# A change to a kernel

A Trainium2 kernel in raw Bass. Each change is traced through the code before it is run; then its result is given, and at the end why.

## The inputs

From the reference program:

~~~python
D_MODEL = 1024
BATCH = 1
SEQ = 256
DEPTH = 2
CHUNK = 64
N_MIXERS = 2
N_CONV_LAYERS = (DEPTH + 1) // 2
N_MLA_LAYERS = DEPTH // 2
D_FF = 2816
FFN_RES_WEIGHT = 0.5
CONV_WIDTH = 31
N_HEADS = 8
QK_NOPE = 128
QK_ROPE = 64
V_HEAD = 128
Q_LORA = 512
KV_LORA = 256
ROPE_THETA = 10000.0
Q_BLOCK = 128
RMS_EPS = 1e-6
POS_OFFSET_MAX = 65536
DEPTH_2 = 1
GRID_W = 64
CTX_LEN = 256
HG_HEADS = 4
HG_DK = 128
HG_DV = 128
HG_KEY = HG_HEADS * HG_DK
HG_VAL = HG_HEADS * HG_DV
HG_CHUNK = 64
ATT_HEADS = 8
ATT_KV_HEADS = 2
ATT_HEAD_DIM = 64
ATT_GROUPS = ATT_HEADS // ATT_KV_HEADS
ATT_Q = ATT_HEADS * ATT_HEAD_DIM
ATT_KV = ATT_KV_HEADS * ATT_HEAD_DIM
ROPE_AXIS_DIM = ATT_HEAD_DIM // 2
N_EXPERTS = 16
EC_CAPACITY_FACTOR = 2
EXPERT_FF = 1024
IN_SPLITS = (HG_KEY, HG_KEY, HG_KEY, HG_VAL, HG_VAL, ATT_Q, ATT_KV, ATT_KV, D_MODEL, D_MODEL)
IN_COLS = 3 * HG_KEY + 2 * HG_VAL + ATT_Q + 2 * ATT_KV + 2 * D_MODEL
N_MOD = 6
NORM_EPS = 1e-6
_drawn_inputs = setup_inputs
def setup_inputs(seed=0):
    out = dict(first_inputs(seed))
    for name, value in second_inputs(seed + 1).items():
        if name != "x":
            out[name + "_2"] = value
    return out
def setup_inputs(seed=0):
    import zlib
    import numpy as np
    out = dict(_drawn_inputs(seed))
    spreads = {}
    factors = {'ffn_norm1': 4.048,
     'mix_norm': 3.57,
     'ffn_norm2': 4.658,
     'conv_norm': 3.602,
     'mla_q_norm': 8.0,
     'mla_kv_norm': 8.0,
     'ctx_2': 4.542,
     'b_mod_2': 3.941,
     'norm2_g_2': 3.02,
     'hg_norm_g_2': 4.694,
     'q_norm_g_2': 8.0,
     'k_norm_g_2': 8.0}
    for name, (base, spread) in spreads.items():
        noise = np.random.default_rng([zlib.crc32(name.encode()), seed]).standard_normal(out[name].shape)
        drawn = base * np.exp(spread * noise) if base else spread * noise
        out[name] = __import__('jax').numpy.asarray(drawn.astype(out[name].dtype))
    for name, factor in factors.items():
        out[name] = (out[name] * factor).astype(out[name].dtype)
    return out
~~~

## The kernel

This version passes the check below. Parts that the changes do not touch are left out, as marked.

~~~python
from contextlib import ExitStack
import numpy as np
import concourse.bass as bass
from concourse import mybir
F32 = mybir.dt.float32
F32R = mybir.dt.float32r
I32 = mybir.dt.int32
U8 = mybir.dt.uint8
BF16 = mybir.dt.bfloat16
ALU = mybir.AluOpType
ACT = mybir.ActivationFunctionType
AX_X = mybir.AxisListType.X
P = 128
D = 1024
KD = D // P
T = 256
TT = T // P
# ... lines 18 to 21 left out
FF_CHUNK = 256
FF_STEPS = FF // FF_CHUNK
CONV_W = 31
# ... lines 25 to 33 left out
EXPERTS, CAP, EFF = 16, 32, 1024
LEVELS = [64, 32, 16, 8, 4, 2, 1]
ROUND_WIDE, ROUND_DIAG = len(LEVELS), len(LEVELS) + 1
ROUNDS = len(LEVELS) + 2
STREAM = [("ffn0", 33), ("pw1", 8), ("mod", 24), ("pw2", 4), ("ffn1", 33), ("ffn2", 33), ("mla_a", 4), ("uq", 4),
          ("ukv", 2), ("mla_o", 4), ("ffn3", 33), ("w_in", 21), ("branch", 4), ("w_out", 4), ("experts", 12 * EXPERTS)]
FIRST = {}
_at = 0
for _name, _n in STREAM:
    FIRST[_name] = _at
    _at += _n
SPLIT = ("ffn0", "pw1", "pw2", "ffn1", "ffn2", "ffn3")
# ... lines 46 to 49 left out
        for _s in range(_n):
            HALF[FIRST[_name] + _s] = 2 * len(HALF)
X_PIECES = {"ffn0": 4, "pw1": 2, "pw2": 2, "ffn1": 4, "ffn2": 4, "ffn3": 4}
X_BEFORE = {name: sum(list(X_PIECES.values())[:i]) for i, name in enumerate(X_PIECES)}
# ... lines 54 to 63 stand in the diff
ROWS_B = {"c_2": 0, "c_ctx_2": 8, "b_mod_2": 16, "norm1_g_2": 64, "norm2_g_2": 72, "hg_lb_logits_2": 80,
          "hg_norm_g_2": 96, "final_norm_g_2": 100}
N_ROWS_B = 108
CONST = {}
def constant_table():
    p = np.arange(P)
    parts = {
        "ident": np.eye(P),
# ... lines 72 to 74 left out
    def rotation(half):
        m = np.zeros((P, P))
        for col in range(P):
            if col % (2 * half) < half:
                m[col + half, col] = -1.0
            else:
                m[col - half, col] = 1.0
# ... lines 82 to 84 left out
    rows = np.repeat(np.arange(T // 64, dtype=np.float32), 64)
# ... lines 86 to 89 left out
    ang = np.where((d // axis_dim == 0)[:, None], rows[None, :], cols[None, :]).astype(np.float32)
# ... lines 91 to 115 left out
def build(nc, x, positions, ffn_norm1, ffn1_w1, ffn1_w3, ffn1_w2, mix_norm, ffn_norm2, ffn2_w1, ffn2_w3, ffn2_w2,
# ... lines 117 to 120 left out
    vectors_a = {"ffn_norm1": ffn_norm1, "mix_norm": mix_norm, "ffn_norm2": ffn_norm2, "conv_norm": conv_norm,
                 "mla_q_norm": mla_q_norm, "mla_kv_norm": mla_kv_norm, "final_norm": final_norm}
    vectors_b = {"c_2": c_2, "c_ctx_2": c_ctx_2, "b_mod_2": b_mod_2, "norm1_g_2": norm1_g_2, "norm2_g_2": norm2_g_2,
                 "hg_lb_logits_2": hg_lb_logits_2, "hg_norm_g_2": hg_norm_g_2, "final_norm_g_2": final_norm_g_2}
    def as_rows(a):
        names = " ".join("abc"[:len(a.shape)])
        flat = a if len(a.shape) == 1 else a.rearrange(f"{names} -> ({names})")
        return flat.rearrange("(r f) -> r f", f=P)
    with ExitStack() as ctx:
        def sb(name, shape, dt=F32):
            return ctx.enter_context(nc.sbuf_tensor(name, shape, dt))
        sems = {}
        def sem(name):
            if name not in sems:
                sems[name] = ctx.enter_context(nc.semaphore(name))
            return sems[name]
        ps = ctx.enter_context(nc.psum_tensor("banks", [P, 8, 512], F32))
        def banks(first, n):
            return ps[:, first:first + n, :].rearrange("p b c -> p (b c)")
# ... lines 140 to 144 left out
        rstd = sb("rstd", [P, 2 * T])
        consts = sb("consts", [P, CONSTANTS.shape[1]])
        mask = sb("mask", [P, len(LEVELS) + 1, P], U8)
        vec_a = sb("vec_a", [P, N_ROWS_A])
        vec_b = sb("vec_b", [P, N_ROWS_B])
        qk_gain = sb("qk_gain", [P, 2])
# ... lines 151 to 153 left out
        tok = sb("tok", [P, TT, D])
# ... lines 155 to 157 left out
        router = sb("router", [P, KD, EXPERTS])
        pos_i = sb("pos_i", [P, T], I32)
# ... lines 160 to 172 left out
        x_split = split_tensor("x_split", [P, 2, KD, T], LOW + HALF_BUFS * SLOT)
        hid_split = split_tensor("hid_split", [P, 2, 2, 2, T], LOW + HALF_BUFS * SLOT + 2 * KD * T)
        def const(name, rows=P):
            a, b = CONST[name]
            return consts[0:rows, a:b]
        ident, ones = const("ident"), const("ones")
# ... lines 179 to 192 left out
        rows_a, rows_b, rows_dw = r0.take(P, rows=N_ROWS_A), r0.take(P, rows=N_ROWS_B), r0.take(D, rows=CONV_W)
        mask_in = r0.take(len(LEVELS) + 1, P).bitcast(I32)
        r1 = Region()
        PAD = CONV_W - 1
        conv_in, conv_acc, glu_sig = r1.take(KD, PAD + T), r1.take(KD, T), r1.take(2, 2 * T)
# ... lines 198 to 255 left out
        def wait_free(sp, n, more=0):
            if n >= SLOTS:
                sp.wait_ge(slot_free, n - SLOTS + 1 + more)
        def wait_full(pe, n, more=0):
            pe.wait_ge(slot_full[n % SLOTS], 16 * (n // SLOTS + 1) + more)
        def wait_done(eng, n, more=0):
            if n in HALF:
                eng.wait_ge(half_done, HALF[n] + 2 + more)
            else:
                eng.wait_ge(slot_free, n + 1 + more)
# ... lines 266 to 286 left out
        def _(sp):
            def load(n, src, view, more=0):
                wait_free(sp, n, more)
                sp.dma_start(view, src).then_inc(slot_full[n % SLOTS], 16)
            def cols(n, w, first, width, k_tiles):
                load(n, w.rearrange("(k p) c -> p k c", p=P)[:, :, first:first + width],
# ... lines 293 to 298 stand in the diff
                def up(n, w, c, more):
                    wait_free(sp, n, more)
                    src = w.rearrange("(k p) (s c) -> s p k c", p=P, c=FF_CHUNK)[bass.ds(c, 1)]
                    sp.dma_start(slot(n).rearrange("p (k c) -> p k c", k=KD),
                                 src.rearrange("o p k c -> p (o k) c")).then_inc(slot_full[n % SLOTS], 16)
                def down(n, c, more):
                    wait_free(sp, n, more)
                    src = w2.rearrange("(s k p) c -> s p k c", p=P, k=2)[bass.ds(c, 1)]
                    sp.dma_start(slot(n).rearrange("p (k c) -> p k c", k=2),
# ... lines 308 to 313 stand in the diff
                    up(n, w1, c + 1, 0)
                    up(n + 1, w3, c + 1, 0)
                    down(n + 2, c, 0)
                with sp.Fori(0, (FF_STEPS - 1 - first) // 2) as i:
                    for j in range(first, first + 2):
# ... lines 319 to 324 left out
            for j in range(KD):
                cols(FIRST["pw1"] + j, conv_w_pw1[0], D * (j % 2) + 256 * (j // 2), 256, KD)
            for c in range(12):
                for half in range(2):
                    n = FIRST["mod"] + 2 * c + half
                    load(n, w_mod_2[0].rearrange("(k p) c -> p k c", p=P)[:, 4 * half:4 * half + 4, 512 * c:512 * c + 512],
                         slot(n).rearrange("p (k c) -> p k c", k=4))
            for j in range(4):
                cols(FIRST["pw2"] + j, conv_w_pw2[0], 256 * j, 256, KD)
# ... lines 334 to 354 left out
            def expert_slot(s, e, more=None):
                n = FIRST["experts"] + 12 * e + s
                view = slot(n).rearrange("p (k c) -> p k c", k=2)
                src = exp_tiles[s][e] if more is None else exp_tiles[s][e:][bass.ds(more, 1)].rearrange("o p k c -> p (o k) c")
                sp.dma_start(view, src).then_inc(slot_full[n % SLOTS], 16)
            for s in range(SLOTS):
                wait_free(sp, FIRST["experts"] + s)
                expert_slot(s, 0)
            sp.wait_ge(sem("merged_ready"), 1)
# ... lines 364 to 366 left out
            for s in range(SLOTS):
                sp.wait_ge(slot_free, FIRST["experts"] + s + 1)
                expert_slot(s, 1)
            with sp.Fori(0, EXPERTS - 2) as i:
                for s in range(12):
                    e, s = (1, s + 6) if s < 6 else (2, s - 6)
                    wait_free(sp, FIRST["experts"] + 12 * e + s, 12 * i)
                    expert_slot(s, e, i)
            for s in range(SLOTS, 12):
                wait_free(sp, FIRST["experts"] + 12 * (EXPERTS - 1) + s)
                expert_slot(s, EXPERTS - 1)
            for t in range(TT):
                sp.wait_ge(sem("rows_out"), 2 * t + 2)
                sp.dma_start(out[0].rearrange("(t p) d -> t p d", p=P)[t], tok[:, t, :]).then_inc(sem("stored"), 16)
            sp.wait_ge(sem("stored"), 16 * TT)
        @block.tensor
        def _(pe):
            mm = pe.matmul
            def done(ins):
                ins.then_inc(slot_free, 1)
# ... lines 387 to 398 left out
            pe.wait_ge(sem("consts_in"), 16)
            pe.wait_ge(sem("x_in"), 16)
            for k in range(KD):
# ... lines 402 to 414 stand in the diff
            x_in = xn[:, :, T:2 * T]
            def ffn(f):
                n0 = FIRST[f"ffn{f}"]
                steps = FF_STEPS * f
                def up(n, bank, more, first=False):
                    for o in range(2):
                        wait_split(n, o, more)
                        for k in range(KD):
                            if first and o == 0 and k % 2 == 0:
# ... lines 424 to 436 left out
                up(n0, 4, 0, first=True)
                sum_squares(f"ffn{f}", KD, T, 7)
                if f > 0:
                    pe.wait_ge(sem("h_updated"), 4 * UPDATES[f])
                for b in range(4):
                    mm(banks(b, 1), zero_w[:, 0:P], zero_w[:, :], start=True, stop=False, skip_group_check=True)
                up(n0 + 1, 6, 0)
                pe.wait_ge(sem("rstd_ready"), NORM[f"ffn{f}"])
# ... lines 445 to 459 left out
            def square_product(name, n_slots, src, bank0=0, k_tiles=KD, half_cols=256):
                for j in range(n_slots):
                    n = FIRST[name] + j
                    wait_full(pe, n)
                    per = half_cols // P
                    for o in range(per):
                        tile = j * per + o
                        for k in range(k_tiles):
                            last = mm(ps[:, bank0 + tile // 2, (tile % 2) * T:(tile % 2) * T + T],
                                      slot(n)[:, k * half_cols + o * P:k * half_cols + o * P + P], src[:, k, :],
                                      start=(k == 0), stop=(k == k_tiles - 1))
# ... lines 471 to 484 stand in the diff
                if j >= 4 and j % 2 == 0:
                    pe.wait_ge(sem("glu_ready"), j // 2 - 1)
                split_product(n, j % 4)
# ... lines 488 to 494 left out
            def tap(q):
# ... lines 496 to 500 left out
                mm(ps[:, 7, c:c + T], diag[:, q % DIAGS, :], conv_in[:, j, w:w + T], start=(w == 0),
                   stop=(w == CONV_W - 1)).then_inc(sem("diag_used"), 1)
            pe.wait_ge(sem("cond_ready"), 1)
            for c in range(12):
                if c >= 2:
                    pe.wait_ge(sem("mod_copied"), c - 1)
                for half in range(2):
                    n = FIRST["mod"] + 2 * c + half
                    wait_full(pe, n)
                    for j in range(4):
                        last = mm(ps[32 * j:32 * j + 32, 5 + c % 2, :], cond_pad[:, 4 * half + j, :],
                                  slot(n)[:, 512 * j:512 * j + 512], start=(half == 0), stop=(half == 1))
# ... lines 513 to 518 left out
            pe.wait_ge(sem("ctx_in"), 16)
            for k in range(KD):
                for t in range(TT):
                    last = pe.transpose(ps[:, k // 2, (k % 2) * T + t * P:(k % 2) * T + t * P + P],
                                        tok[:, t, k * P:k * P + P], ident)
            last.then_inc(sem("ctx_turned"), 1)
# ... lines 525 to 531 stand in the diff
            ffn(1)
            ffn(2)
            sum_squares("mla", KD, T, 4)
            pe.wait_ge(sem("xn_ready"), XN["mla"])
            for j in range(4):
                n = FIRST["mla_a"] + j
                wait_full(pe, n)
                for o in range(2):
                    for k in range(KD):
                        if j < 3:
                            last = mm(ps[:, j, o * T:o * T + T], slot(n)[:, k * 256 + o * P:k * 256 + o * P + P],
                                      x_in[:, k, :], start=(k == 0), stop=(k == KD - 1))
                        else:
                            last = mm(ps[64 * o:64 * o + 64, j, 0:T], slot(n)[:, k * ROPE:k * ROPE + ROPE],
                                      x_in[:, k, :], start=(k == 0), stop=(k == KD - 1))
                done(last)
            sum_squares("mla_q", 4, T, 4)
            sum_squares("mla_kv", 2, T, 7, 4)
            pe.wait_ge(sem("xn_ready"), XN["mla_kv"])
# ... lines 551 to 786 left out
            pe.wait_ge(sem("router_in"), 16)
# ... lines 788 to 822 left out
            def expert(more, e, take, first=False, final=False):
# ... lines 824 to 833 left out
                pe.wait_ge(sem("x_exp_taken"), 2 if first else 2 + KD)
# ... lines 835 to 851 left out
                for d in range(KD):
                    half = d // 4
# ... lines 854 to 857 left out
            def take_first(s):
                if s < SLOTS:
                    wait_full(pe, FIRST["experts"] + s)
                    return slot(FIRST["experts"] + s)
# ... lines 862 to 873 left out
            expert(0, 0, take_first, first=True)
            def take_later(s, more, e):
                n = FIRST["experts"] + 12 * e + s
# ... lines 877 to 881 left out
            sum_squares("final2", KD, T, 4)
            pe.wait_ge(sem("xn_ready"), XN["final2"])
            for t in range(TT):
                for k in range(KD):
                    last = pe.transpose(ps[:, 2 * t + k // 4, (k % 4) * P:(k % 4) * P + P], x_in[:, k, t * P:t * P + P], ident)
                    if k % 4 == 3:
                        last.then_inc(sem("out_turned"), 1)
# ... lines 889 to 915 stand in the diff
                act.wait_ge(sem("log_ready"), NORM[m])
                fn(rstd[:, region:region + n], std[:, region:region + n], ACT.Exp, scale=-0.5
                   ).then_inc(sem("rstd_ready"), 1)
            x_in = xn[:, :, T:2 * T]
            def split_hi(n, o, columns=True, more_halves=0, more_full=0):
# ... lines 921 to 927 left out
                fn(half_part(n, o, 0), half_slot(n, o, columns), ACT.Copy).then_inc(sem("half_hi"), 1)
# ... lines 929 to 931 left out
            def x_hi(norm):
                for g in range(2):
                    if g == 0:
                        act.wait_ge(sem("xn_half"), XN_HALF[norm])
                    else:
                        act.wait_ge(sem("xn_ready"), XN[norm])
                    fn(x_split[:, 0, 4 * g:4 * g + 4, :], x_in[:, 4 * g:4 * g + 4, :], ACT.Copy).then_inc(sem("x_hi"), 1)
            def ffn(f, gain):
# ... lines 940 to 942 left out
                for k in range(KD):
                    if k % 2 == 0 and f > 0:
                        act.wait_ge(sem("h_updated"), 4 * (UPDATES[f] - 1) + k // 2 + 1)
                    ins = fn(x_split[:, 0, k, :], h[:, k, :], ACT.Copy, scale=gain[:, k:k + 1])
                    if k % 2 == 1:
                        ins.then_inc(sem("x_hi"), 1)
                split_hi(n0 + 1, 0)
                square(h[:, :, :], 0, T)
# ... lines 951 to 955 left out
                def hidden_hi(c, more):
                    act.wait_ge(sem("hidden_ready"), steps + c + 1 + more)
                    fn(hid_split[:, c % 2, 0, :, :], hidden[:, c % 2, :, :], ACT.Copy).then_inc(sem("hid_hi"), 1)
# ... lines 959 to 970 left out
            def gains(name, layer):
                return vec_a[:, ROWS_A[name] + KD * layer:ROWS_A[name] + KD * layer + KD]
            def shift(m, c, half):
                act.wait_ge(sem("xn_ready"), XN[m])
                for k in range(KD):
# ... lines 976 to 986 stand in the diff
            act.wait_ge(sem("vectors_ready"), 1)
            fn(cond_pad[:, :, 0:2], vec_b[:, 0:2 * KD].rearrange("p (c k) -> p k c", c=2), ACT.Silu
               ).then_inc(sem("cond_ready"), 1)
            for i in range(KD // 2):
                if i < KD // 2 - 1:
                    split_hi_slot(FIRST["pw1"] + 2 * i + 2)
                    split_hi_slot(FIRST["pw1"] + 2 * i + 3)
                wait_done(act, FIRST["pw1"] + 2 * i + 1)
# ... lines 995 to 998 left out
            for c in range(12):
                for q in range(len(taps) * c // 12, len(taps) * (c + 1) // 12):
# ... lines 1001 to 1003 left out
                    fn(diag[:, q % DIAGS, :], ident, ACT.Copy, scale=w_dw[:, j, w:w + 1]).then_inc(sem("diag_ready"), 1)
# ... lines 1005 to 1007 left out
                fn(mod_rows[:, c % 2, :], ps[:, 5 + c % 2, :], ACT.Copy).then_inc(sem("mod_copied"), 1)
            split_hi_slot(FIRST["pw2"])
            split_hi_slot(FIRST["pw2"] + 1)
            act.wait_ge(sem("diag_used"), PE_TILES * CONV_W)
            fn(conv_acc[:, KD - PE_TILES:KD, :].rearrange("p k t -> p (k t)"), ps[:, 7, 0:PE_TILES * T], ACT.Copy
               ).then_inc(sem("taps_copied"), 1)
            act.wait_ge(sem("ctx_turned"), 1)
            fn(xn[:, :, 0:T], banks(0, 4).rearrange("p (k t) -> p k t", t=T), ACT.Copy).then_inc(sem("ctx_copied"), 1)
            square(banks(0, 4).rearrange("p (k t) -> p k t", t=T), 0, T)
            root("context", 4, D, region=T)
            act.wait_ge(sem("taps_copied"), 1)
            act.wait_ge(sem("conv_done"), KD - PE_TILES)
            square(conv_acc, 0, T)
            root("conv_out", 4, D)
            for g in range(2):
                if g == 0:
                    act.wait_ge(sem("xn_half"), XN_HALF["conv_out"])
                else:
                    act.wait_ge(sem("xn_ready"), XN["conv_out"])
                x_g = x_in[:, 4 * g:4 * g + 4, :]
                fn(x_split[:, 0, 4 * g:4 * g + 4, :], x_g, ACT.Silu)
                fn(x_g, x_g, ACT.Silu).then_inc(sem("x_hi"), 1)
            split_hi_slot(FIRST["pw2"] + 2)
            split_hi_slot(FIRST["pw2"] + 3)
            act.wait_ge(sem("floor_logits"), 1)
            fn(lb_tmp[:, 0:2], lb_tmp[:, 0:2], ACT.Exp).then_inc(sem("floor_exp"), 1)
# ... lines 1034 to 1041 stand in the diff
            fn(cos_t, turns, ACT.Sin).then_inc(sem("trig_ready"), 1)
            wait_done(act, FIRST["mla_a"] + 1)
            square(banks(0, 2).rearrange("p (k t) -> p k t", t=T), 0, T)
            wait_done(act, FIRST["mla_a"] + 2)
            square(banks(2, 1).rearrange("p (k t) -> p k t", t=T), 4, T)
            wait_done(act, FIRST["mla_a"] + 3)
            fn(rope_in[:, 4, :], ps[:, 3, 0:T], ACT.Copy)
            root("mla_q", 4, Q_LORA)
            root("mla_kv", 7, KV_LORA, region=T)
            for j in range(4):
                b = 5 if j % 2 == 0 else 0
                wait_done(act, FIRST["uq"] + j)
                fn(q_nope[:, 2 * j:2 * j + 2, :].rearrange("p a t -> p (a t)"), ps[:, b, :], ACT.Copy)
                fn(rope_in[:, j, :], ps[:, b + 1, 0:T], ACT.Copy).then_inc(sem("uq_taken"), 1)
            for j in range(2):
                wait_done(act, FIRST["ukv"] + j)
                fn(k_nope[:, 4 * j:4 * j + 4, :].rearrange("p a t -> p (a t)"), banks(0, 2), ACT.Copy)
                fn(v_tok[:, :, 4 * j:4 * j + 4, :].rearrange("p s a v -> p s (a v)"), ps[:, 2:4, :], ACT.Copy
# ... lines 1060 to 1068 left out
            def mla_copy(hd):
# ... lines 1070 to 1072 left out
                fn(mla_pt[:, hd % 2, :, :].rearrange("p b q -> p (b q)"), ps[:, 2 + hd % 2, 0:3 * P], ACT.Copy
                   ).then_inc(sem("mla_pt"), 1)
            for i in range(MLA_HEADS + 1):
                if i < MLA_HEADS:
                    mla_exp(i)
# ... lines 1078 to 1088 stand in the diff
                act.wait_ge(sem("decay_ready"), r + 1)
                d = decay[:, r % 2].rearrange("p d h t -> p (d h t)")
                fn(d, d, ACT.Exp).then_inc(sem("decay_exp"), 1)
            def taken(step):
# ... lines 1093 to 1100 left out
                if name == "q":
                    last = fn(hg_q[:, 2 * s:2 * s + 2, :].rearrange("p a t -> p (a t)"), one, ACT.Copy)
# ... lines 1103 to 1106 left out
                elif name == "i":
                    last = fn(hg_v[:, :, 256 * i:256 * i + 256].rearrange("p (b t) c -> p b t c", b=2),
                              two.rearrange("p b (t c) -> p b t c", c=256), ACT.Copy)
                elif name == "g":
                    last = fn(hg_gate[:, 2 * i:2 * i + 2, :].rearrange("p a t -> p (a t)"), one, ACT.Silu)
                elif name == "aq":
                    last = fn(att_q[:, 2 * i:2 * i + 2, :].rearrange("p a t -> p (a t)"), one, ACT.Copy)
                elif name == "ak":
                    last = fn(att_k, two, ACT.Copy)
                elif name == "av":
                    last = fn(att_v.rearrange("p b c -> p (b c)"), one, ACT.Copy)
# ... lines 1118 to 1139 left out
            fn(key_dec_t.rearrange("p d s c -> p (d s c)"), banks(0, 4), ACT.Copy).then_inc(sem("key_dec_t_ready"), 1)
            act.wait_ge(sem("state_product"), 1)
            fn(state0.rearrange("p d h v -> p (d h v)"), banks(4, 2), ACT.Copy).then_inc(sem("state_ready"), 1)
# ... lines 1143 to 1147 left out
            fn(o_sq.rearrange("p a t -> p (a t)"), banks(0, 2), ACT.Square).then_inc(sem("hg_sq_ready"), 1)
            act.wait_ge(sem("hg_sumsq"), 1)
            o_flat = o_hg.rearrange("p a t -> p (a t)")
            fn(o_flat, banks(2, 2), ACT.Ln, bias=eps_col[:, 0:1], scale=1.0 / P).then_inc(sem("hg_log"), 1)
# ... lines 1152 to 1154 left out
            fn(att_rinv, banks(4, 4), ACT.Ln, bias=eps_col[:, 0:1], scale=1.0 / ATT_HD).then_inc(sem("att_log"), 1)
# ... lines 1156 to 1166 left out
            def att_copy(u):
# ... lines 1168 to 1170 left out
                fn(att_pt[:, u % 2, :, :].rearrange("p k q -> p (k q)"), ps[:, 2 + u % 2, :], ACT.Copy
                   ).then_inc(sem("att_pt"), 1)
            for i in range(n_units + 1):
                if i < n_units:
                    att_exp(i)
                if i == LATER_UNIT + 1:
                    taken(EARLY + 3)
                if i >= 1:
# ... lines 1179 to 1186 stand in the diff
                last = fn(x_in[:, k, :], x_in[:, k, :], ACT.Identity, bias=mod[:, 3 * KD + k, 0:1])
            last.then_inc(sem("modulated"), 1)
            act.wait_ge(sem("logits_ready"), 1)
            fn(aff_e.rearrange("p t e -> p (t e)"), aff_e.rearrange("p t e -> p (t e)"), ACT.Exp).then_inc(sem("aff_exp"), 1)
            act.wait_ge(sem("rows_back"), 1)
            fn(tok[:, :, :].rearrange("p t d -> p (t d)"), banks(4, 4), ACT.Copy).then_inc(sem("rows_copied"), 1)
            def pick_of(more, e):
                fn(pick_cur, picks[:, TT:2 * TT, e:, :][:, :, bass.ds(more, 1), :].rearrange("p k o c -> p k (o c)"),
                   ACT.Copy).then_inc(sem("pick_cur_ready"), 1)
            def rows_of(more, e):
                fn(x_cur, x_exp[:, :, e * CAP:][:, :, bass.ds(more * CAP, CAP)], ACT.Copy).then_inc(sem("x_cur_ready"), 1)
            def spread_of(more, e):
                act.wait_ge(sem("spread_turned"), more + (e + 1))
                fn(spread_cur[0:64, :], ps[0:64, 7, T:2 * T], ACT.Copy).then_inc(sem("spread_cur_ready"), 1)
            def expert(more, first=False, final=False):
                n = FIRST["experts"]
                wait_done(act, n + 3, more * 12)
                fn(half_g[0:64, :], ps[64:128, 4, :], ACT.Copy).then_inc(sem("half_g_ready"), 1)
# ... lines 1205 to 1207 left out
                fn(half_u[0:64, :], ps[64:128, 5, :], ACT.Copy).then_inc(sem("half_u_ready"), 1)
# ... lines 1209 to 1211 left out
                fn(hid_t.rearrange("p (h c) s -> p h c s", h=2),
                   ps[:, 7, 0:256].rearrange("p (c h s) -> p h c s", c=4, h=2), ACT.Copy).then_inc(sem("hid_t_ready"), 1)
                if first:
                    for k in range(KD):
                        act.wait_ge(sem("x_exp_product"), 2 + k + 1)
                        fn(x_exp[:, k, FIRST_EXPERTS * CAP:], ps[:, 4 + k % 2, 0:(EXPERTS - FIRST_EXPERTS) * CAP], ACT.Copy
# ... lines 1218 to 1222 left out
                fn(half_y[0:64, :], ps[64:128, 6, :], ACT.Copy).then_inc(sem("half_y_ready"), 1)
# ... lines 1224 to 1228 left out
            for b in range(2):
                act.wait_ge(sem("x_exp_product"), b + 1)
                fn(x_exp[:, 4 * b:4 * b + 4, 0:FIRST_EXPERTS * CAP],
                   ps[:, 4 + b, :].rearrange("p (k c) -> p k c", k=4), ACT.Copy).then_inc(sem("x_exp_taken"), 1)
            act.wait_ge(sem("x_exp_taken"), 2)
            rows_of(0, 0)
            spread_of(0, 0)
            expert(0, first=True)
# ... lines 1237 to 1244 stand in the diff
                    act.wait_ge(sem("out_turned"), 2 * t + c + 1)
                    fn(tok[:, t, 512 * c:512 * c + 512], ps[:, 2 * t + c, :], ACT.Copy).then_inc(sem("rows_out"), 1)
        @block.vector
        def _(dve):
            steps = [0]
            def step(ins):
                ins.then_inc(sem("dve_step"), 1)
                steps[0] += 1
            def settle():
                dve.wait_ge(sem("dve_step"), steps[0])
            x_in = xn[:, :, T:2 * T]
# ... lines 1256 to 1263 stand in the diff
                for k in range(k_tiles):
                    last = dve.scalar_tensor_tensor(dst[:, k, :], src[:, k, :], gain[:, k:k + 1],
                                                    rstd[:, region:region + T], ALU.mult, ALU.mult)
                    if m in XN_HALF and k == 3:
                        last.then_inc(sem("xn_half"), 1)
                last.then_inc(sem("xn_ready"), 1)
            def x_lo(name):
                for g in range(2):
                    dve.wait_ge(sem("x_hi"), X_BEFORE[name] + g + 1)
                    hi, lo = (x_split[:, part, 4 * g:4 * g + 4, :] for part in range(2))
                    dve.tensor_tensor(lo, x_in[:, 4 * g:4 * g + 4, :], hi.bitcast(F32), ALU.subtract
                                      ).then_inc(sem("x_split_ready"), 1)
            def split_lo(n, o, columns=True, more_halves=0):
                dve.wait_ge(sem("half_hi"), HALF[n] + o + 1 + more_halves)
                ins = dve.tensor_tensor(half_part(n, o, 1), half_slot(n, o, columns), half_part(n, o, 0).bitcast(F32),
                                        ALU.subtract)
                ins.then_inc(sem("half_split") if o == 0 else slot_free, 1)
            def split_lo_slot(n, columns=True):
                for o in range(2):
# ... lines 1283 to 1289 stand in the diff
                        ins = dve.scalar_tensor_tensor(x_split[:, 1, k, :], h[:, k, :], after[1][:, k:k + 1],
                                                       x_split[:, 0, k, :].bitcast(F32), ALU.mult, ALU.subtract)
# ... lines 1292 to 1297 stand in the diff
                    if after is not None and piece >= 1:
                        lo(piece - 1)
                if after is not None:
                    lo(3)
            def ffn(f, after_slot=None, after=None):
# ... lines 1303 to 1305 left out
                dve.wait_ge(sem("rstd_ready"), NORM[f"ffn{f}"])
                scale = rstd[:, 0:T].unsqueeze(1).to_broadcast([P, 2, T])
# ... lines 1308 to 1336 left out
                if after_slot is not None:
                    split_lo_slot(after_slot)
                wait_done(dve, n0 + 32)
                update(0.5, after)
            split_lo_slot(FIRST["ffn0"])
            update(None, ("ffn0", gains("ffn_norm1", 0)))
# ... lines 1343 to 1359 stand in the diff
            def glu(pair):
                dve.wait_ge(sem("glu_sig_ready"), pair + 1)
                dve.tensor_tensor(conv_in[:, 2 * pair:2 * pair + 2, PAD:PAD + T],
# ... lines 1363 to 1365 left out
            def taps(pair, first, last):
                if first == 0:
# ... lines 1368 to 1370 left out
                for w in range(first, last):
                    for j in (2 * pair, 2 * pair + 1):
                        u = conv_in[:, j, w:w + T]
# ... lines 1374 to 1376 left out
                        else:
                            dve.wait_ge(sem("dve_step"), tap_done[j])
                            ins = dve.scalar_tensor_tensor(conv_acc[:, j, :], u, w_dw[:, j, w:w + 1],
                                                           conv_acc[:, j, :], ALU.mult, ALU.add)
                            if w < CONV_W - 1:
                                step(ins)
                                tap_done[j] = steps[0]
                            else:
                                ins.then_inc(sem("conv_done"), 1)
# ... lines 1386 to 1403 left out
            x_lo("pw2")
            split_lo_slot(FIRST["pw2"] + 2)
            split_lo_slot(FIRST["pw2"] + 3)
            r = ROWS_B["hg_lb_logits_2"]
# ... lines 1408 to 1422 left out
            bias = vec_b[:, ROWS_B["b_mod_2"]:ROWS_B["b_mod_2"] + 48].unsqueeze(2).to_broadcast([P, 48, 2])
            step(dve.tensor_tensor(mod[:, :, :], ps[:, 4, T:T + 96].rearrange("p (f c) -> p f c", c=2), bias, ALU.add))
            settle()
            for i, (first, c, g) in enumerate(((KD, 0, "norm1_g_2"), (KD, 1, "norm1_g_2"), (4 * KD, 0, "norm2_g_2"))):
                ins = dve.scalar_tensor_tensor(gain_mod[:, i, :], mod[:, first:first + KD, c], 1.0,
                                               vec_b[:, ROWS_B[g]:ROWS_B[g] + KD], ALU.add, ALU.mult)
                ins.then_inc(sem("mod_ready"), 1)
            dve.wait_ge(sem("mod_ready"), 3)
            dve.wait_ge(sem("mod_ready"), 3)
            dve.wait_ge(sem("ctx_copied"), 1)
            normed("context", xn[:, :, 0:T], xn[:, :, 0:T], gain_mod[:, 1, :], region=T)
            split_lo_slot(FIRST["ffn1"])
            wait_done(dve, FIRST["pw2"] + 3)
            update(1.0, ("ffn1", gains("ffn_norm2", 0)))
            ffn(1, after_slot=FIRST["ffn2"], after=("ffn2", gains("ffn_norm1", 1)))
            ffn(2)
            dve.wait_ge(sem("positions_in"), 16)
            step(dve.tensor_copy(pos_f, pos_i[:, :]))
            settle()
            step(dve.tensor_scalar(ang, pos_f, const("inv_freq"), None, ALU.mult))
# ... lines 1443 to 1456 left out
            dve.wait_ge(sem("h_updated"), 4 * 4)
            normed("mla", x_in, h[:, :, :], gains("mix_norm", 1))
            latent_ps = banks(0, 3).rearrange("p (k t) -> p k t", t=T)
            r = ROWS_A["mla_q_norm"]
            normed("mla_q", latent_n[:, 0:4, :], latent_ps[:, 0:4, :], vec_a[:, r:r + 4])
            normed("mla_kv", latent_n[:, 4:6, :], latent_ps[:, 4:6, :], vec_a[:, r + 4:r + 6], region=T)
# ... lines 1463 to 1468 left out
            turned = banks(5, 3)[:, 0:5 * T].rearrange("p (a t) -> p a t", t=T)
# ... lines 1470 to 1492 left out
            for i in range(MLA_HEADS + 2):
                if i < MLA_HEADS:
                    mla_max(i)
                if i < MLA_HEADS:
# ... lines 1497 to 1509 stand in the diff
            for dr, (key, log) in enumerate(((key_f, log_f), (key_b, log_b))):
                dve.wait_ge(sem("proj_taken"), 4 + 2 * dr)
                for hd in range(HG_HEADS):
                    step(dve.tensor_scalar(key[:, hd, :], key[:, hd, :], floor[:, 1, dr, hd:hd + 1], None, ALU.mult))
            for dr, log in enumerate((log_f, log_b)):
# ... lines 1515 to 1603 left out
            dve.wait_ge(sem("gains_in"), 64)
# ... lines 1605 to 1620 left out
            step(dve.tensor_tensor(sq[:, 0:4, :], banks(4, 2).rearrange("p (a t) -> p a t", t=T), sin_q, ALU.mult))
            step(dve.tensor_tensor(sq[:, 4:6, :], banks(6, 1).rearrange("p (a t) -> p a t", t=T), sin_k, ALU.mult))
# ... lines 1623 to 1640 left out
            for br, gate in ((0, gate_a), (1, gate_b)):
                for j in range(2):
                    wait_done(dve, FIRST["branch"] + 2 * br + j)
                    o = (merged if br == 0 else gate_b)[:, 4 * j:4 * j + 4, :]
                    dve.tensor_tensor(o, banks(2 * j, 2).rearrange("p (a t) -> p a t", t=T), gate[:, 4 * j:4 * j + 4, :],
# ... lines 1646 to 1653 stand in the diff
                    last.then_inc(sem("h_updated"), 1)
            dve.wait_ge(sem("h_updated"), 4 * 7)
            normed("experts", x_in, h[:, :, :], gain_mod[:, 2, :])
            dve.wait_ge(sem("router_scores"), 1)
# ... lines 1658 to 1672 left out
            src, other = aff_t, (work_a, work_b)
            for i in range(CAP // 8):
                settle()
                step(dve.max(top8[E16, :], src[E16, :]))
                settle()
                dst = other[i % 2]
                step(dve.match_replace(dst[E16, :], top8[E16, :], src[E16, :], -1.0))
                src = dst
# ... lines 1681 to 1710 left out
            for k in range(KD):
                last = dve.scalar_tensor_tensor(h[:, k, :], ps[:, k // 2, (k % 2) * T:(k % 2) * T + T],
                                                mod[:, 5 * KD + k, 0:1], h[:, k, :], ALU.mult, ALU.add)
                if k % 2 == 1:
                    last.then_inc(sem("h_updated"), 1)
            dve.wait_ge(sem("h_updated"), 4 * 8)
# ... lines 1717 to 1736 left out
~~~

## The check

Each version is built for the chip and then run in the instruction-level simulator with its race detector on. The run must end, and the outputs must be finite and agree with the reference within bounds. A version can fail by a data race, a semaphore race, a deadlock, NaN or inf, wrong values, a read of memory that it has not written, or a refusal by the build. The simulator fills memory that was never written with NaN and refuses most reads of bytes that still belong to an earlier tile.

## Change 1, to the kernel above

~~~diff
--- before.py
+++ after.py
@@ -54,10 +54,13 @@
 NORMS = ("ffn0", "conv_in", "context", "conv_out", "ffn1", "ffn2", "mla", "mla_q", "mla_kv", "ffn3", "final1", "tokens",
          "experts", "final2")
 NORM = {name: i + 1 for i, name in enumerate(NORMS)}
-NORMED = ("conv_in", "conv_out", "context", "mla", "mla_q", "mla_kv", "final1", "tokens", "experts", "final2")
+SQ_PIECES = {name: 4 if name in ("conv_in", "mla", "final1", "tokens", "experts", "final2") else 1 for name in NORMS}
+SQ_BEFORE = {name: sum(SQ_PIECES[m] for m in NORMS[:i]) for i, name in enumerate(NORMS)}
+NORMED = ("conv_in", "conv_out", "context", "mla", "mla_q", "mla_kv", "tokens", "experts", "final2")
 XN = {name: i + 1 for i, name in enumerate(NORMED)}
 XN_HALF = {"conv_in": 1, "conv_out": 2}
 UPDATES = {0: 0, 1: 2, 2: 3, 3: 5}
+ROWS_FIRST = 32
 ROWS_A = {"ffn_norm1": 0, "mix_norm": 16, "ffn_norm2": 32, "conv_norm": 48, "mla_q_norm": 56, "mla_kv_norm": 60,
           "final_norm": 62}
 N_ROWS_A = 70
@@ -293,6 +296,26 @@
                      slot(n)[:, 0:k_tiles * width].rearrange("p (k c) -> p k c", k=k_tiles))
             sp.dma_start(consts[:, :], constants).then_inc(sem("consts_in"), 16)
             sp.dma_start(tok[:, :, :], x[0].rearrange("(t p) d -> p t d", p=P)).then_inc(sem("x_in"), 16)
+            def rows_in(names):
+                for name, rows, row, a in names:
+                    src = as_rows(a)
+                    sp.dma_start(rows[row:row + src.shape[0], :], src
+                                 ).then_inc(sem("first_gains_in" if row < ROWS_FIRST and rows is rows_a else "rows_in"), 16)
+            vectors = [(name, rows_a, row, vectors_a[name]) for name, row in ROWS_A.items()] + \
+                      [(name, rows_b, row, vectors_b[name]) for name, row in ROWS_B.items()]
+            rows_in(vectors[:2])
+            def small_inputs():
+                rows_in(vectors[2:])
+                sp.dma_start(rows_dw, conv_w_dw[0]).then_inc(sem("rows_in"), 16)
+                for j, g in enumerate((q_norm_g_2, k_norm_g_2)):
+                    for half in range(2):
+                        sp.dma_start(qk_gain[64 * half:64 * half + 64, j:j + 1], g.rearrange("a d -> d a")
+                                     ).then_inc(sem("gains_in"), 16)
+                sp.dma_start(mask_in, masks).then_inc(sem("masks_in"), 16)
+                sp.dma_start(router[:, :, :], w_router_2[0].rearrange("(k p) e -> p k e", p=P)).then_inc(sem("router_in"), 16)
+                sp.dma_start(pos_i[:, :], positions.partition_broadcast(P)).then_inc(sem("positions_in"), 16)
+                sp.wait_ge(sem("x_turned"), 4)
+                sp.dma_start(tok[:, :, :], ctx_2[0].rearrange("(t p) d -> p t d", p=P)).then_inc(sem("ctx_in"), 16)
             def ffn(f):
                 n0 = FIRST[f"ffn{f}"]
                 w1, w3, w2 = w_ffn[f]
@@ -308,6 +331,8 @@
                                  src.rearrange("o p k c -> p (o k) c")).then_inc(slot_full[n % SLOTS], 16)
                 up(n0, w1, 0, 0)
                 up(n0 + 1, w3, 0, 0)
+                if f == 0:
+                    small_inputs()
                 first = 2 if f == 0 else 0
                 for c in range(first):
                     n = n0 + 2 + 3 * c
@@ -402,13 +427,16 @@
                 for t in range(TT):
                     last = pe.transpose(ps[:, 2 + k // 2, (k % 2) * T + t * P:(k % 2) * T + t * P + P],
                                         tok[:, t, k * P:k * P + P], ident)
-            last.then_inc(sem("x_turned"), 1)
-            pe.wait_ge(sem("first_gain_in"), 16)
-            pe.transpose(ps[:, 0, 0:2 * KD], rows_a[0:2 * KD, :], ident[0:2 * KD, 0:2 * KD]
-                         ).then_inc(sem("first_gain_turned"), 1)
+                if k % 2 == 1:
+                    last.then_inc(sem("x_turned"), 1)
+            pe.wait_ge(sem("first_gains_in"), 32)
+            pe.transpose(ps[:, 0, 0:ROWS_FIRST], rows_a[0:ROWS_FIRST, :], ident[0:ROWS_FIRST, 0:ROWS_FIRST]
+                         ).then_inc(sem("first_gains_turned"), 1)
             def sum_squares(m, k_tiles, n, bank, first=0):
-                pe.wait_ge(sem("squares_ready"), NORM[m])
+                per = k_tiles // SQ_PIECES[m]
                 for k in range(k_tiles):
+                    if k % per == 0:
+                        pe.wait_ge(sem("squares_ready"), SQ_BEFORE[m] + k // per + 1)
                     last = mm(ps[:, bank, 0:n], ones[:, 0:P], squares[:, first + k, 0:n],
                               start=(k == 0), stop=(k == k_tiles - 1))
                 last.then_inc(sem("sumsq_ready"), 1)
@@ -471,14 +499,14 @@
                     done(last)
             pe.wait_ge(sem("gains_ready"), 1)
             ffn(0)
-            pe.wait_ge(sem("rows_in"), 16 * (len(ROWS_A) - 1 + len(ROWS_B) + 1))
+            sum_squares("conv_in", KD, T, 4)
+            pe.wait_ge(sem("rows_in"), 16 * (len(ROWS_A) - 2 + len(ROWS_B) + 1))
             pe.transpose(ps[:, 5, 0:N_ROWS_B], rows_b, ident[0:N_ROWS_B, 0:N_ROWS_B])
             pe.transpose(ps[:, 5, N_ROWS_B:N_ROWS_B + N_ROWS_A], rows_a, ident[0:N_ROWS_A, 0:N_ROWS_A])
             for k in range(KD):
                 last = pe.transpose(ps[:, 6, k * CONV_W:(k + 1) * CONV_W], rows_dw[:, k * P:k * P + P],
                                     ident[0:CONV_W, 0:CONV_W])
             last.then_inc(sem("rows_turned"), 1)
-            sum_squares("conv_in", KD, T, 4)
             wait_x("pw1")
             for j in range(KD):
                 n = FIRST["pw1"] + j
@@ -525,7 +553,7 @@
             sum_squares("context", KD, T, 4)
             sum_squares("conv_out", KD, T, 4)
             wait_x("pw2")
-            pe.wait_ge(sem("squares_ready"), NORM["context"])
+            pe.wait_ge(sem("squares_ready"), SQ_BEFORE["context"] + 1)
             for j in range(4):
                 split_product(FIRST["pw2"] + j, j)
             pe.wait_ge(sem("mod_ready"), 3)
@@ -889,27 +917,20 @@
         @block.scalar
         def _(act):
             fn = act.activation
-            for rows, table, inputs in ((rows_a, ROWS_A, vectors_a), (rows_b, ROWS_B, vectors_b)):
-                for name, first in table.items():
-                    src = as_rows(inputs[name])
-                    act.dma_start(rows[first:first + src.shape[0], :], src
-                                  ).then_inc(sem("first_gain_in" if name == "ffn_norm1" else "rows_in"), 16)
-            act.dma_start(rows_dw, conv_w_dw[0]).then_inc(sem("rows_in"), 16)
-            for j, g in enumerate((q_norm_g_2, k_norm_g_2)):
-                for half in range(2):
-                    act.dma_start(qk_gain[64 * half:64 * half + 64, j:j + 1], g.rearrange("a d -> d a")
-                                  ).then_inc(sem("gains_in"), 16)
-            act.dma_start(mask_in, masks).then_inc(sem("masks_in"), 16)
-            act.dma_start(router[:, :, :], w_router_2[0].rearrange("(k p) e -> p k e", p=P)).then_inc(sem("router_in"), 16)
-            act.dma_start(pos_i[:, :], positions.partition_broadcast(P)).then_inc(sem("positions_in"), 16)
-            act.wait_ge(sem("x_turned"), 1)
-            fn(h[:, :, :].rearrange("p k t -> p (k t)"), banks(2, 4), ACT.Copy).then_inc(sem("h_loaded"), 1)
-            act.dma_start(tok[:, :, :], ctx_2[0].rearrange("(t p) d -> p t d", p=P)).then_inc(sem("ctx_in"), 16)
+            for piece in range(4):
+                act.wait_ge(sem("x_turned"), piece + 1)
+                fn(h[:, 2 * piece:2 * piece + 2, :].rearrange("p k t -> p (k t)"), ps[:, 2 + piece, :], ACT.Copy
+                   ).then_inc(sem("h_loaded"), 1)
             act.wait_ge(sem("gains_ready"), 1)
             def square(src, first, n):
                 k_tiles = src.shape[1]
                 fn(squares[:, first:first + k_tiles, 0:n], src, ACT.Square).then_inc(sem("squares_ready"), 1)
+            def square_pieces(count, before):
+                for piece in range(4):
+                    act.wait_ge(sem(count), before + piece + 1)
+                    square(h[:, 2 * piece:2 * piece + 2, :], 2 * piece, T)
             def root(m, bank, dim, region=0, n=T):
+                act.preload_act_table_set("natural_log_exp_and_others")
                 act.wait_ge(sem("sumsq_ready"), NORM[m])
                 fn(std[:, region:region + n], ps[:, bank, 0:n], ACT.Ln, bias=eps_col[:, 0:1],
                    scale=1.0 / dim).then_inc(sem("log_ready"), 1)
@@ -976,11 +997,10 @@
                     o = xn[:, k, half * T:half * T + T]
                     last = fn(o, o, ACT.Identity, bias=mod[:, k, c:c + 1])
                 last.then_inc(sem("modulated"), 1)
-            act.wait_ge(sem("h_loaded"), 1)
+            act.wait_ge(sem("h_loaded"), 4)
             ffn(0, gains("ffn_norm1", 0))
             split_hi_slot(FIRST["pw1"])
-            act.wait_ge(sem("h_updated"), 4 * 1)
-            square(h[:, :, :], 0, T)
+            square_pieces("h_updated", 0)
             split_hi_slot(FIRST["pw1"] + 1)
             root("conv_in", 4, D)
             x_hi("conv_in")
@@ -1034,8 +1054,7 @@
             shift("context", 1, 0)
             ffn(1, gains("ffn_norm2", 0))
             ffn(2, gains("ffn_norm1", 1))
-            act.wait_ge(sem("h_updated"), 4 * 4)
-            square(h[:, :, :], 0, T)
+            square_pieces("h_updated", 4 * 3)
             root("mla", 4, D)
             act.wait_ge(sem("angles_ready"), 1)
             fn(sin_t, ang, ACT.Sin).then_inc(sem("trig_ready"), 1)
@@ -1078,11 +1097,9 @@
                 if i >= 1:
                     mla_copy(i - 1)
             ffn(3, gains("ffn_norm2", 1))
-            act.wait_ge(sem("h_updated"), 4 * 6)
-            square(h[:, :, :], 0, T)
+            square_pieces("h_updated", 4 * 5)
             root("final1", 4, D)
-            act.wait_ge(sem("xn_ready"), XN["final1"])
-            square(h[:, :, :], 0, T)
+            square_pieces("h_normed", 0)
             root("tokens", 6, D)
             shift("tokens", 0, 1)
             def decay_exp(r):
@@ -1179,8 +1196,7 @@
                     att_copy(i - 1)
             act.wait_ge(sem("att_out"), n_units)
             fn(o_att.rearrange("p a t -> p (a t)"), banks(4, 2), ACT.Copy).then_inc(sem("o_att_ready"), 1)
-            act.wait_ge(sem("h_updated"), 4 * 7)
-            square(h[:, :, :], 0, T)
+            square_pieces("h_updated", 4 * 6)
             root("experts", 0, D)
             act.wait_ge(sem("xn_ready"), XN["experts"])
             for k in range(KD):
@@ -1237,8 +1253,7 @@
             with act.Fori(1, EXPERTS - 1) as e:
                 expert(e)
             expert(EXPERTS - 1, final=True)
-            act.wait_ge(sem("h_updated"), 4 * 8)
-            square(h[:, :, :], 0, T)
+            square_pieces("h_updated", 4 * 7)
             root("final2", 4, D)
             for t in range(TT):
                 for c in range(2):
@@ -1256,8 +1271,8 @@
             dve.memset(cond_pad, 0.0).then_inc(sem("pad_cleared"), 1)
             step(dve.memset(zero_w[:, :], 0.0))
             dve.memset(eps_col[:, :], EPS).then_inc(sem("eps_set"), 1)
-            dve.wait_ge(sem("first_gain_turned"), 1)
-            dve.tensor_copy(vec_a[:, 0:2 * KD], ps[:, 0, 0:2 * KD]).then_inc(sem("gains_ready"), 1)
+            dve.wait_ge(sem("first_gains_turned"), 1)
+            dve.tensor_copy(vec_a[:, 0:ROWS_FIRST], ps[:, 0, 0:ROWS_FIRST]).then_inc(sem("gains_ready"), 1)
             def normed(m, dst, src, gain, region=0):
                 dve.wait_ge(sem("rstd_ready"), NORM[m])
                 k_tiles = dst.shape[1]
@@ -1283,7 +1298,7 @@
                     split_lo(n, o, columns)
             def gains(name, layer=0):
                 return vec_a[:, ROWS_A[name] + KD * layer:ROWS_A[name] + KD * layer + KD]
-            def update(factor, after):
+            def update(factor, after, slots=None):
                 def lo(piece):
                     dve.wait_ge(sem("x_hi"), X_BEFORE[after[0]] + piece + 1)
                     for k in (2 * piece, 2 * piece + 1):
@@ -1292,6 +1307,8 @@
                     ins.then_inc(sem("x_split_ready"), 1)
                 for piece in range(4):
                     if factor is not None:
+                        if slots is not None:
+                            wait_done(dve, slots + piece)
                         hp = h[:, 2 * piece:2 * piece + 2, :].rearrange("p k t -> p (k t)")
                         dve.scalar_tensor_tensor(hp, ps[:, piece, :], factor, hp, ALU.mult, ALU.add
                                                  ).then_inc(sem("h_updated"), 1)
@@ -1343,17 +1360,17 @@
             ffn(0, after_slot=FIRST["pw1"])
             dve.wait_ge(sem("h_updated"), 4 * 1)
             split_lo_slot(FIRST["pw1"] + 1)
+            normed("conv_in", x_in, h[:, :, :], gains("mix_norm", 0))
+            x_lo("pw1")
             dve.wait_ge(sem("rows_turned"), 1)
             step(dve.tensor_copy(vec_b[:, :], ps[:, 5, 0:N_ROWS_B]))
-            step(dve.tensor_copy(vec_a[:, 2 * KD:N_ROWS_A], ps[:, 5, N_ROWS_B + 2 * KD:N_ROWS_B + N_ROWS_A]))
+            step(dve.tensor_copy(vec_a[:, ROWS_FIRST:N_ROWS_A], ps[:, 5, N_ROWS_B + ROWS_FIRST:N_ROWS_B + N_ROWS_A]))
             dve.tensor_copy(w_dw[:, :, :].rearrange("p k w -> p (k w)"), ps[:, 6, 0:KD * CONV_W]
                             ).then_inc(sem("vectors_ready"), 1)
             dve.wait_ge(sem("masks_in"), 16)
             step(dve.tensor_copy(mask[:, :, :], mask_in))
             settle()
             step(dve.memset(conv_in[:, :, 0:PAD], 0.0))
-            normed("conv_in", x_in, h[:, :, :], gains("mix_norm", 0))
-            x_lo("pw1")
             split_lo_slot(FIRST["pw1"] + 2)
             split_lo_slot(FIRST["pw1"] + 3)
             tap_done = {}
@@ -1497,13 +1514,17 @@
                     mla_norm(i)
                 if i >= 2:
                     mla_take(i - 2)
-            wait_done(dve, FIRST["mla_o"] + 3)
+            update(1.0, ("ffn3", gains("ffn_norm2", 1)), FIRST["mla_o"])
             split_lo_slot(FIRST["ffn3"])
-            update(1.0, ("ffn3", gains("ffn_norm2", 1)))
             ffn(3)
             dve.wait_ge(sem("h_updated"), 4 * 6)
-            normed("final1", h[:, :, :], h[:, :, :], gains("final_norm"))
-            dve.wait_ge(sem("xn_ready"), XN["final1"])
+            dve.wait_ge(sem("rstd_ready"), NORM["final1"])
+            for k in range(KD):
+                ins = dve.scalar_tensor_tensor(h[:, k, :], h[:, k, :], gains("final_norm")[:, k:k + 1], rstd[:, 0:T],
+                                               ALU.mult, ALU.mult)
+                if k % 2 == 1:
+                    ins.then_inc(sem("h_normed"), 1)
+            dve.wait_ge(sem("h_normed"), 4)
             normed("tokens", x_in, h[:, :, :], gain_mod[:, 0, :])
             step(dve.memset(pre_x[:, :, :, 0:1], 0.0))
             step(dve.memset(pre_c[:, :, :, 0:1], 0.0))
@@ -1646,8 +1667,9 @@
                                       ALU.mult).then_inc(sem("branch_taken"), 1)
             dve.wait_ge(sem("branch_taken"), 4)
             dve.tensor_tensor(merged, merged, gate_b, ALU.add).then_inc(sem("merged_ready"), 1)
-            wait_done(dve, FIRST["w_out"] + 3)
             for k in range(KD):
+                if k % 2 == 0:
+                    wait_done(dve, FIRST["w_out"] + k // 2)
                 last = dve.scalar_tensor_tensor(h[:, k, :], ps[:, 4 + k // 2, (k % 2) * T:(k % 2) * T + T],
                                                 mod[:, 2 * KD + k, 0:1], h[:, k, :], ALU.mult, ALU.add)
                 if k % 2 == 1:
~~~

### Trace

1. The hunks, in order.
   - Tables: `SQ_PIECES` and `SQ_BEFORE` are new, `final1` leaves `NORMED`, `ROWS_FIRST = 32`.
   - SP: small loads move here from ACT. The first two vectors go before ffn0, the rest inside it, and the `tok` reload waits on `x_turned` 4.
   - PE: `x_turned` counts to 4, a 32-row transpose writes bank 0, `sum_squares` waits per piece.
   - PE: conv_in's sum (bank 4) goes ahead of the row transposes (banks 5, 6). The pw2 wait is recounted.
   - ACT: four `h` copies (banks 2 to 5), `square_pieces`, a table preload in `root`, and piecewise squares for conv_in, mla, final1, tokens, experts and final2.
   - DVE: a 32-column gain copy, `update(..., slots)`, conv_in norm before the row copies, mla_o update before the ffn3 split, final1 norm counted by `h_normed`, w_out update per slot.

2. Small loads. `rows_in(vectors[:2])` covers ffn_norm1 at row 0 and mix_norm at row 16. Both are below 32 and in `rows_a`, so `first_gains_in` reaches 32, the value PE waits for. Does `c_2` at row 0 leak into that semaphore? No: `rows is rows_a` is false for it. The rest is 5 + 8 vectors plus `rows_dw`, 14 increments; the wait is 16 * (7 - 2 + 8 + 1) = 16 * 14. Both waits are for the full total, which the Trainium skill's DMA page requires before data counts as landed. `gains_in` keeps four loads, 64.

3. Can SP stall inside `small_inputs`? It waits `x_turned` 4. PE raises that after `consts_in` and `x_in`, both issued earlier on SP. PE's next wait, `first_gains_in`, is also on loads issued earlier. No cycle. Increments come at k = 1, 3, 5, 7, and the fourth follows the last read of `tok`, so the ctx load does not overwrite live data.

4. `h` load. Piece 0 reads bank 2 after k = 0 and 1, which are the tiles of bank 2 + k//2 = 2; PE is then in bank 3. Piece 3 reads bank 5 after k = 7. No bank is shared. ACT waits `h_loaded` 4 before ffn(0) scales `h`, and DVE reads `h` only after `x_hi`.

5. Gains. The transpose writes `ps[:, 0, 0:32]` and DVE copies 32 columns. The later copy fills 32 to 69 from 108 + 32 up to 178, inside bank 5. `mix_norm` layer 0 is columns 16 to 23, so the earlier conv_in norm reads written gains. The full `rows_a` transpose also reads rows 0 to 31, already covered by PE's earlier wait.

6. Square counts. `SQ_BEFORE`: ffn0 0, conv_in 1, context 5, conv_out 6, ffn1 7, ffn2 8, mla 9, mla_q 13, mla_kv 14, ffn3 15, final1 16, tokens 20, experts 24, final2 28. ACT emits 1, 4, 1, 1, 1, 1, 4, 1, 1, 1, 4, 4, 4, 4 in that order. In the eight-tile piecewise case per = 2, with waits at k = 0, 2, 4, 6, matching two tiles per square. mla_q has per = 4 and waits for 14; mla_kv has per = 2 and waits for 15. The pw2 wait becomes 6, the context square.

7. Is `squares` overwritten while PE sums? Tokens squares start after `h_normed`, which follows `rstd_ready`, hence `sumsq_ready` of final1. Each other set starts behind updates later than the previous norm. Closed on the printed accesses.

8. `square_pieces` bases against `h_updated`: conv_in 0, mla 12, final1 20, experts 24, final2 28. Updates 1, 4, 6, 7 and 8 end at 4, 16, 24, 28 and 32. Each base is four below its end. Sum banks are 4, 4, 4, 6, 0 and 4, while the updates still draining read banks 0 to 3, or 4 to 7 for w_out, whose sum uses bank 0. No bank meets two engines here.

9. conv_in reorder. PE: sum, rows transposed, then `wait_x("pw1")`. ACT: pieces, split of pw1+1, root, `x_hi`, then `vectors_ready`. DVE: pw1+1 low parts, norm, `x_lo`, `rows_turned`, copies. Norm needs only the sum, `x_lo` needs ACT's `x_hi`, and `rows_turned` needs only DMAs and PE. No cycle. Banks 5 and 6 are rewritten by mod products only after `cond_ready`, which ACT raises after `vectors_ready`. The pad memset still follows mask copy and `settle`, and precedes the first glu on DVE.

10. mla_o update. `square_product` puts tiles 2j and 2j+1 in bank j, so slot j done means bank j complete. mla_o is not in `SPLIT`, so `wait_done` is `slot_free >= n + 1`. Could DVE's `split_lo_slot(FIRST["ffn3"])` raise `slot_free` before PE's own increments? It now follows `update`, whose piece 3 waits mla_o + 3. Does `lo(0)` hang on ACT? ACT produces `x_hi` for k = 1 after `h_updated` 17, raised by piece 0; its `split_hi(n0 + 1, 0)` comes later. The ACT lines before that loop are left out. PE zeroes banks 0 to 3 only after `h_updated` 20.

11. One consequence of step 10, as far as the printed lines show: ACT may now write `x_split[:, 0, 0..1, :]` once mla_o slot 0 is done, while PE still reads the attention output for slots 1 to 3. Formerly `wait_done(dve, FIRST["mla_o"] + 3)` came first. Do these buffers share bytes? `x_split` sits at `LOW + HALF_BUFS * SLOT`, but the MLA layout is left out. This stays an open risk and not a finding.

12. w_out update. k = 0, 2, 4, 6 wait slots 0 to 3 and read bank 4 + k//2. Slot j fills bank 4 + j by the same form with `bank0=4`; the call is left out, but the old update read these banks. `h` has no other printed reader then except ACT's counted squares.

13. final1. DVE multiplies `h` in place after `rstd_ready`, with `h_normed` at k = 1, 3, 5, 7. ACT squares pieces at 1 to 4; DVE waits 4 before the tokens norm. `rstd` is rewritten for tokens only after all four pieces have been squared and summed. `XN` shrinks by one and `normed` is called once less, so the later counts agree; `XN_HALF` entries come first and keep 1 and 2.

14. Preload. `act.preload_act_table_set("natural_log_exp_and_others")` names a set which, by the Trainium skill's ScalarE page, holds both ln and exp, the functions `root` uses. It touches no tensor. That the builder accepts the method is not shown.

15. Weighing. No printed line yields a failure. The riskiest new access is the early mla_o update and the `x_split` write behind it. The bank side closes with `wait_done(dve, slots + piece)`, and the `slot_free` order closes with piece 3 before the ffn3 split. The unseen memory layout of step 11 would give a data race and ranks first among the remaining risks; refusal of the preload ranks next. The forecast is a pass.

Verdict before the run: it passes the check (chance of passing: 77 in 100).

### Result

The version passed the check.

## Why change 1 passed

A near version failed with a data race:

~~~text
RaceCondition: Single-core race (core 0)
WRITE(x_split_50) without proper synchronization with prior op READ(x_split_50) which is PE instruction #2424, but this WRITE is only synchronized with PE instructions through #2397.
Prior Instruction I-2125 :  PE Matmult out=[dt.float32@banks_set+1792:[[4096, 128], [1, 256]]] in=[dt.float32r@x_split_50_set:[[4096, 128], [1, 256]], dt.float32r@w_split_49_set+3072:[[8192, 128], [1, 128]]] start_tensor_calc=False stop_tensor_calc=False tile_size=(128, 128) tile_position=(0, 0) 
[cut]
~~~

From that version to this one:

~~~diff
--- before.py
+++ after.py
@@ -1450,5 +1450,6 @@
             normed("context", xn[:, :, 0:T], xn[:, :, 0:T], gain_mod[:, 1, :], region=T)
             split_lo_slot(FIRST["ffn1"])
-            update(1.0, ("ffn1", gains("ffn_norm2", 0)), FIRST["pw2"])
+            wait_done(dve, FIRST["pw2"] + 3)
+            update(1.0, ("ffn1", gains("ffn_norm2", 0)))
             ffn(1, after_slot=FIRST["ffn2"], after=("ffn2", gains("ffn_norm1", 1)))
             ffn(2)
~~~

The easiest place to break is the new per-slot `update`. Its `wait_done(dve, slots + piece)` raises `h_updated` after one slot. At pw2, ACT's ffn can then write `x_split[:, 0, k, :]` while PE still works on a later slot.

That is fatal there. PE runs `split_product(FIRST["pw2"] + j, j)` on the split input that follows `wait_x("pw2")`. The near version passed `FIRST["pw2"]` as `slots`. The message's prior read is a matmult with output at `banks_set+1792`, which is 3 * 512 + 256: bank 3, second half, so pw2's last slot. It reads `x_split_50_set` at offset 0, the k = 0 high part. The new write is ordered with PE only through #2397, not #2424. The printed part of the message does not name the writer; ACT's k = 0 copy for ffn1 is likely.

This version keeps `wait_done(dve, FIRST["pw2"] + 3)` before `update(1.0, ("ffn1", ...))`, so every pw2 read is done before `h_updated` moves.

The per-slot form is used at mla_o, which is not in `SPLIT`, so its products likely do not read `x_split`; w_out has its own per-slot waits and no split follows it. The mla_o call and layout are left out, but the race detector found no conflict. The rule, that a write must be ordered after earlier reads, comes from the message.

On a chip. No chip run of this version is shown, and a pass in the simulator leaves that open.

The trace in hindsight. The forecast was right. Step 11 named the real kind of risk, but left it open. No step set pw2, where the full wait stays, against mla_o. The result settles step 14 and the race risk of step 11: the detector found no conflict at mla_o, and the build accepted the preload.

Step 9, "Norm needs only the sum": `normed` waits `rstd_ready`, raised by ACT. Also "`rows_turned` needs only DMAs and PE": the transposes now stand behind `sum_squares("conv_in", ...)`, which waits `squares_ready` up to 5 from ACT. No cycle follows.

Step 7, "Each other set starts behind updates": the context squares wait `ctx_turned`, the conv_out squares `taps_copied` and `conv_done`, and the mla_q and mla_kv squares wait for `mla_a` slots through `wait_done`.

Steps 10 and 12 rest on left-out mla_o and w_out calls.

To carry over. When an update is split to run per product slot, check what its early increments release on other engines, here a rewrite of `x_split`, and whether the remaining products still read that buffer.
